# A change to a kernel

A Trainium2 kernel in Tile. Each change is traced through the code before it is run; then its result is given, and at the end why.

## The inputs

From the reference program:

~~~python
D_MODEL = 1024
BATCH = 1
SEQ = 1024
DEPTH = 1
EXPAND = 2
D_INNER = EXPAND * D_MODEL
D_CONV = D_INNER // 2
D_RET = D_INNER - D_CONV
RET_HEADS = 4
RET_QK_DIM = 256
RET_V_DIM = D_RET // RET_HEADS
CONV_WIDTH = 31
CHUNK = 128
ROPE_BASE = 10000.0
NORM_EPS = 1e-6
N_IN = 3 * D_CONV + 2 * RET_HEADS * RET_QK_DIM + 2 * D_RET
kernel_name = "hybrid_conformer_conv_retention_adaln"
_first_inputs = setup_inputs
_narrow_inputs = setup_inputs
_drawn_inputs = setup_inputs
def setup_inputs(seed: int = 0) -> dict:
    key = jax.random.key(seed)
    ks = jax.random.split(key, 16)
    f32 = jnp.float32
    nrm = lambda k, shape, s: jax.random.normal(k, shape, f32) * s
    return {
        "x": nrm(ks[0], (BATCH, SEQ, D_MODEL), 1.0),
        "c": nrm(ks[1], (BATCH, D_MODEL), 1.0),
        "ada_w": nrm(ks[2], (DEPTH, D_MODEL, 3 * D_MODEL), 0.5 * D_MODEL ** -0.5),
        "ada_b": nrm(ks[3], (DEPTH, 3 * D_MODEL), 0.02),
        "norm_g": 1.0 + nrm(ks[4], (DEPTH, D_MODEL), 0.02),
        "w_in": nrm(ks[5], (DEPTH, D_MODEL, N_IN), D_MODEL ** -0.5),
        "conv_w": nrm(ks[6], (DEPTH, CONV_WIDTH, D_CONV), CONV_WIDTH ** -0.5),
        "conv_b": nrm(ks[7], (DEPTH, D_CONV), 0.02),
        "conv_ln_g": 1.0 + nrm(ks[8], (DEPTH, D_CONV), 0.02),
        "conv_ln_b": nrm(ks[9], (DEPTH, D_CONV), 0.02),
        "conv_pw": nrm(ks[10], (DEPTH, D_CONV, D_CONV), D_CONV ** -0.5),
        "ret_gn_g": 1.0 + nrm(ks[11], (DEPTH, D_RET), 0.02),
        "ret_gn_b": nrm(ks[12], (DEPTH, D_RET), 0.02),
        "w_out": nrm(ks[13], (DEPTH, D_INNER, D_MODEL), D_INNER ** -0.5),
        "final_g": 1.0 + nrm(ks[14], (D_MODEL,), 0.02),
    }
def setup_inputs(seed=0):
    import zlib
    import numpy as np
    out = dict(_first_inputs(seed))
    spreads = {}
    factors = {'ada_b': 3.791,
     'norm_g': 8.0,
     'conv_b': 27.429,
     'conv_ln_g': 41.248,
     'conv_ln_b': 39.522,
     'ret_gn_g': 27.845,
     'ret_gn_b': 27.975,
     'final_g': 8.34}
    for name, (base, spread) in spreads.items():
        noise = np.random.default_rng([zlib.crc32(name.encode()), seed]).standard_normal(out[name].shape)
        drawn = base * np.exp(spread * noise) if base else spread * noise
        out[name] = __import__('jax').numpy.asarray(drawn.astype(out[name].dtype))
    for name, factor in factors.items():
        out[name] = (out[name] * factor).astype(out[name].dtype)
    return out
def setup_inputs(seed=0):
    out = dict(_narrow_inputs(seed))
    wider = {'conv_ln_g': 4.64, 'conv_ln_b': 4.65, 'ret_gn_g': 4.6, 'ret_gn_b': 4.6, 'final_g': 3.26}
    for name, times in wider.items():
        mean = out[name].mean()
        out[name] = (mean + times * (out[name] - mean)).astype(out[name].dtype)
    return out
def setup_inputs(seed=0):
    import zlib
    import numpy as np
    out = dict(_drawn_inputs(seed))
    spreads = {}
    factors = {}
    for name, (base, spread) in spreads.items():
        noise = np.random.default_rng([zlib.crc32(name.encode()), seed]).standard_normal(out[name].shape)
        drawn = base * np.exp(spread * noise) if base else spread * noise
        out[name] = __import__('jax').numpy.asarray(drawn.astype(out[name].dtype))
    for name, factor in factors.items():
        out[name] = (out[name] * factor).astype(out[name].dtype)
    return out
~~~

## The kernel

This version passes the check below.

~~~python
from contextlib import ExitStack
import concourse.bass as bass
import concourse.tile as tile
from concourse import mybir
from concourse._compat import with_exitstack
F32 = mybir.dt.float32
F32R = mybir.dt.float32r
AF = mybir.ActivationFunctionType
ALU = mybir.AluOpType
P = 128
S = 1024
D = 1024
H = 4
KT = D // P
TT = S // P
CW = 31
PAD = CW - 1
EPS = 1e-6
TAPS_LATER = 3000
LOADS_EARLIER = 800
PAD_SW = 24
PAD_W = 88
CH = 256
NCH = S // CH
HALF = 512
EARLY = (8, 0, 9, 1)
HK = KT // 2
STD = (22, 23)
PAIRS = ([("b", 10, 11), ("a", 2, 3), ("q", 24, 25), ("b", 12, 13), ("a", 4, 5), ("k", 32, 33), ("b", 14, 15),
          ("a", 6, 7), ("q", 26, 27), ("r", 40, 41), ("k", 34, 35), ("r", 42, 43), ("q", 28, 29), ("g", 16, 17),
          ("k", 36, 37), ("r", 44, 45), ("q", 30, 31), ("r", 46, 47), ("k", 38, 39), ("g", 18, 19), ("g", 20, 21)])
V_C, V_SH, V_SC, V_NG, V_CB, V_LG, V_LB, V_GG, V_GB, V_CW = 0, 8, 16, 24, 32, 40, 48, 56, 64, 72
V_N = V_CW + KT * CW
K_G, K_G2, K_KD = 0, 2 * H, 4 * H
K_N = 6 * H
CHUNK_DECAY = [float((1.0 - 2.0 ** (-5.0 - h)) ** CH) for h in range(H)]
@with_exitstack
def hybrid_layer(ctx: ExitStack, tc: tile.TileContext, x, vec, c_row, ada_ss, ada_g, adab_g, w_e, w_s, w_p, w_v,
                 w_pw, w_out, final_g, cs, masks, kc, ident, out):
    nc = tc.nc
    SUB, ADD, MUL = ALU.subtract, ALU.add, ALU.mult
    const = ctx.enter_context(tc.tile_pool(name="const", bufs=1))
    big = ctx.enter_context(tc.tile_pool(name="big", bufs=1))
    dram = ctx.enter_context(tc.tile_pool(name="dram", bufs=1, space=bass.MemoryType.DRAM))
    mmp = ctx.enter_context(tc.tile_pool(name="mm", bufs=4, space=bass.MemoryType.PSUM))
    d_y = dram.tile([KT, P, S], F32, name="d_y")
    d_cg = dram.tile([KT, P, S], F32, name="d_cg")
    d_yr = dram.tile([KT, P, S], F32, name="d_yr")
    d_yc = dram.tile([KT, P, S], F32, name="d_yc")
    d_a = dram.tile([KT, P, S], F32, name="d_a")
    d_sg = dram.tile([KT, P, S], F32, name="d_sg")
    d_b12 = dram.tile([HK, P, HALF], F32, name="d_b12")
    d_qk = dram.tile([2, H, P, 2, S], F32, name="d_qk")
    d_v = dram.tile([2, P, TT, HALF], F32, name="d_v")
    def split(hi, lo, src, eng=None):
        nc.scalar.copy(hi, src)
        (eng or nc.vector).tensor_tensor(lo, src, hi.bitcast(F32), op=SUB)
    def load_w(src, shape, name, pool, eng=None):
        raw = pool.tile(shape, F32, tag="raw", name=f"raw_{name}", bufs=2)
        nc.sync.dma_start(raw, src)
        hi = pool.tile(shape, F32R, tag="hi", name=f"hi_{name}")
        lo = pool.tile(shape, F32R, tag="lo", name=f"lo_{name}")
        split(hi, lo, raw, eng)
        return hi, lo
    def mm3(ps, lh, ll, rh, rl, start, stop, more=False):
        nc.tensor.matmul(ps, lh, rh, start=start, stop=False, skip_group_check=more)
        nc.tensor.matmul(ps, lh, rl, start=False, stop=False, skip_group_check=more)
        nc.tensor.matmul(ps, ll, rh, start=False, stop=stop, skip_group_check=more)
    def unit(wh, wl, rh, rl, name, halves_first=False, pool=None, tag="mm"):
        ps = [(pool or mmp).tile([P, HALF], F32, tag=tag, name=f"ps_{name}_{i}") for i in range(2)]
        order = [(k, i) for k in range(KT) for i in range(2)]
        if halves_first:
            order.sort(key=lambda o: o[1])
        for k, i in order:
            sl = slice(i * HALF, (i + 1) * HALF)
            mm3(ps[i], wh[:, k], wl[:, k], rh[k][:, sl], rl[k][:, sl], k == 0, k == KT - 1)
        return ps
    vec_t = const.tile([P, V_N], F32, name="vec_t")
    ident_t = const.tile([P, P], F32, name="ident_t")
    kc_t = const.tile([P, K_N], F32, name="kc_t")
    ones_t = const.tile([P, P], F32, name="ones_t")
    nc.vector.memset(ones_t, 1.0)
    mhalf = const.tile([P, 8], F32, name="mhalf")
    nc.vector.memset(mhalf, -0.5)
    cact = const.tile([P, KT], F32, name="cact")
    shift = const.tile([P, KT], F32, name="shift")
    gsc = const.tile([P, KT], F32, name="gsc")
    ysum = const.tile([P, S], F32, name="ysum")
    def col(base, k):
        return vec_t[:, base + k:base + k + 1]
    def bcast_rsqrt(pool, psp, sums, scale, n, rb):
        v = pool.tile([P, n], F32, tag="rs_v", name="rs_v")
        nc.vector.tensor_scalar(v, sums, scale, EPS, op0=MUL, op1=ADD)
        r = pool.tile([P, n], F32, tag="rs_r", name="rs_r")
        nc.gpsimd.tensor_tensor(r, v, mhalf[:, :n], op=ALU.pow)
        for j in range(n):
            dg = pool.tile([P, P], F32, tag="rs_d", name="rs_d", bufs=4)
            nc.vector.tensor_scalar(dg, ident_t, r[:, j:j + 1], None, op0=MUL)
            nc.tensor.matmul(rb[:, j * P:(j + 1) * P], ones_t, dg, start=True, stop=True)
    xts = [big.tile([P, D], F32, tag="big", name=f"xt{t}", bufs=17) for t in range(TT)]
    uh = [big.tile([P, S], F32R, tag="big", name=f"uh{k}", bufs=17) for k in range(KT)]
    ul = [big.tile([P, S], F32R, tag="big", name=f"ul{k}", bufs=17) for k in range(KT)]
    conv_ctx = ctx.enter_context(ExitStack())
    convp = conv_ctx.enter_context(tc.tile_pool(name="conv", bufs=2, side="right"))
    S1, S2 = slice(0, HALF), slice(HALF, S)
    head_ctx = ctx.enter_context(ExitStack())
    whp = head_ctx.enter_context(tc.tile_pool(name="wh", bufs=2))
    hp = head_ctx.enter_context(tc.tile_pool(name="head", bufs=1))
    xs_ctx = ctx.enter_context(ExitStack())
    xs_p = xs_ctx.enter_context(tc.tile_pool(name="xs", bufs=1, side="right"))
    xs_p.tile([P, PAD_SW], F32, name="pads")
    xs = xs_p.tile([P, KT, S], F32, name="xs")
    sw = xs_ctx.enter_context(tc.tile_pool(name="sw", bufs=2, side="right"))
    hps = head_ctx.enter_context(tc.tile_pool(name="headps", bufs=1, space=bass.MemoryType.PSUM))
    def head():
        cbc = hp.tile([P, D], F32, name="cbc")
        junk2 = hp.tile([P, D], mybir.dt.bfloat16, name="junk2")
        junk = hp.tile([P, D], mybir.dt.bfloat16, name="junk")
        scg = hp.tile([P, KT], F32, name="scg")
        def halves(i):
            return slice(i * HALF, (i + 1) * HALF)
        def load_mod(k):
            aw = hp.tile([P, 2, D], F32, tag="aw", name=f"aw{k}", bufs=3)
            nc.sync.dma_start(aw, ada_ss[k])
            return aw
        def load_we(k):
            raw = whp.tile([P, 4 * P], F32, tag="raw", name=f"wer{k}")
            nc.sync.dma_start(raw, w_e[k])
            hi = whp.tile([P, 4 * P], F32R, tag="hi", name=f"weh{k}")
            lo = whp.tile([P, 4 * P], F32R, tag="lo", name=f"wel{k}")
            nc.scalar.copy(hi, raw)
            nc.vector.tensor_tensor(lo, raw, hi.bitcast(F32), op=SUB)
            return hi, lo
        def load_x(t):
            nc.sync.dma_start(xts[t], x[t])
        def norm(t, xt_):
            ms = hp.tile([P, 1], F32, tag="ms", name=f"ms{t}", bufs=3)
            nc.scalar.activation(junk2, xt_, AF.Square, scale=D ** -0.5, accum_out=ms)
            nc.gpsimd.tensor_scalar(ms, ms, EPS, None, op0=ADD)
            nc.gpsimd.tensor_tensor(ms, ms, mhalf[:, 0:1], op=ALU.pow)
            nc.vector.tensor_scalar(xt_, xt_, ms, None, op0=MUL)
            for q in range(2):
                tp = hps.tile([P, 4, P], F32, tag=("paa", "pbb", "pcc", "pdd")[(2 * t + q) % 4], name=f"xp{t}{q}")
                for j in range(4):
                    k = 4 * q + j
                    nc.tensor.transpose(tp[:, j], xt_[:, k * P:(k + 1) * P], ident_t)
                dst = xs[:, 4 * q:4 * q + 4, t * P:(t + 1) * P]
                if q == 0 and t < 7:
                    nc.scalar.copy(dst, tp)
                else:
                    nc.vector.tensor_copy(dst, tp)
        def mod(k, aw):
            m = mg = hp.tile([P, 2], F32, tag="mod", name=f"mod{k}", bufs=2)
            for j in ((1,) if k == 0 else (0, 1)):
                nc.vector.scalar_tensor_tensor(junk, aw[:, j], 1.0, cbc, op0=MUL, op1=MUL, accum_out=m[:, j:j + 1])
            if k == 0:
                m = mmp.tile([P, 2], F32, tag="mm", name="mod0p")
                for c in range(KT):
                    nc.tensor.matmul(m[:, 0:1], aw[:, 0, c * P:(c + 1) * P], cact[:, c:c + 1],
                                     start=c == 0, stop=c == KT - 1)
            nc.scalar.activation(shift[:, k:k + 1], m[:, 0:1], AF.Identity, bias=col(V_SH, k))
            nc.scalar.activation(gsc[:, k:k + 1], mg[:, 1:2], AF.Identity, scale=col(V_NG, k), bias=scg[:, k:k + 1])
        def make_u(k, sl):
            g, b = gsc[:, k:k + 1], shift[:, k:k + 1]
            nc.scalar.activation(uh[k][:, sl], xs[:, k, sl], AF.Identity, scale=g, bias=b)
            nc.scalar.activation(xs[:, k, sl], xs[:, k, sl], AF.Identity, scale=g, bias=b)
            nc.vector.tensor_tensor(ul[k][:, sl], xs[:, k, sl], uh[k][:, sl].bitcast(F32), op=SUB)
        crow = const.tile([1, D], F32, tag="sig", name="crow")
        nc.sync.dma_start(crow, c_row)
        nc.scalar.activation(crow, crow, AF.Silu)
        nc.sync.dma_start(ident_t, ident)
        for t in range(TT):
            load_x(t)
            if t == 1:
                nc.sync.dma_start(vec_t, vec)
                nc.scalar.activation(cact, vec_t[:, V_C:V_C + KT], AF.Silu)
        aw = load_mod(0)
        we = load_we(0)
        for i in range(2):
            cp = hps.tile([P, HALF], F32, tag=("pcc", "pdd")[i], name=f"cp{i}")
            nc.tensor.matmul(cp, ones_t[0:1, :], crow[:, halves(i)], start=True, stop=True)
            nc.vector.tensor_copy(cbc[:, halves(i)], cp)
        nc.vector.tensor_scalar(scg, vec_t[:, V_SC:V_SC + KT], 1.0, None, op0=ADD)
        nc.vector.tensor_tensor(scg, scg, vec_t[:, V_NG:V_NG + KT], op=MUL)
        for t in range(4):
            norm(t, xts[t])
        mod(0, aw)
        make_u(0, halves(0))
        for t in range(4, TT):
            norm(t, xts[t])
        make_u(0, halves(1))
        ps = [[mmp.tile([P, HALF], F32, tag="mm", name=f"ps_e{n}{i}") for i in range(2)] for n in range(2)]
        ps += [[hps.tile([P, HALF], F32, tag=t, name=f"ps_{t}") for t in u] for u in (("pcc", "pbb"), ("paa", "pdd"))]
        def step(k, we, n, i):
            mm3(ps[n][i], we[0][:, n * P:(n + 1) * P], we[1][:, n * P:(n + 1) * P], uh[k][:, halves(i)],
                ul[k][:, halves(i)], k == 0, k == KT - 1)
        for i in range(2):
            for n in range(4):
                step(0, we, n, i)
        for k in range(1, KT):
            aw = load_mod(k)
            we = load_we(k)
            mod(k, aw)
            make_u(k, slice(0, S))
            for n in range(4):
                for i in range(2):
                    step(k, we, n, i)
        raw = hp.tile([P, len(STD), D], F32, tag="aw", name="raw_s", bufs=3)
        nc.sync.dma_start(raw, w_s)
        ws = []
        for j, n in enumerate(STD):
            hi = sw.tile([P, KT, P], F32R, tag="hi", name=f"hi_s{n}")
            lo = sw.tile([P, KT, P], F32R, tag="lo", name=f"lo_s{n}")
            split(hi, lo, raw[:, j].rearrange("p (k c) -> p k c", k=KT))
            ws.append((hi, lo))
        return ps, ws
    def conv_taps(m, ap=None, yp=None):
        with tc.high_priority(offset=-TAPS_LATER):
            if ap is None:
                ap = convp.tile([P, PAD + S], F32, tag="a", name=f"a{m}")
                nc.gpsimd.memset(ap[:, :PAD], 0.0)
                nc.sync.dma_start(ap[:, PAD:], d_a[m])
            y = convp.tile([P, S], F32, tag="y", name=f"y{m}", bufs=1)
            acc = y if yp is None else yp.tile([P, S], F32, tag="y", name=f"yp{m}")
            nc.scalar.activation(acc, ap[:, 0:S], AF.Identity, scale=col(V_CW, m * CW), bias=col(V_CB, m))
            for j in range(1, CW):
                nc.vector.scalar_tensor_tensor(acc, ap[:, j:j + S], col(V_CW, m * CW + j), acc, op0=MUL, op1=ADD)
            if yp is not None:
                nc.scalar.copy(y, acc)
            (nc.gpsimd if yp is None else nc.sync).dma_start(d_y[m], y)
            if m == 0:
                nc.gpsimd.tensor_copy(ysum, y)
            else:
                nc.gpsimd.tensor_tensor(ysum, ysum, y, op=ADD)
    def conv_early(m, ps):
        sg = const.tile([P, S], F32, tag="sig", name=f"sig{m}")
        for i in range(2):
            nc.scalar.activation(sg[:, i * HALF:(i + 1) * HALF], ps[0][i], AF.Sigmoid)
        ap = convp.tile([P, PAD + S], F32, tag="a", name=f"a{m}")
        nc.gpsimd.memset(ap[:, :PAD], 0.0)
        for i in range(2):
            sl = slice(i * HALF, (i + 1) * HALF)
            nc.vector.tensor_tensor(ap[:, PAD + i * HALF:PAD + (i + 1) * HALF], ps[1][i], sg[:, sl], op=MUL)
        return ap
    def values_ps(t, ws, name):
        ps = mmp.tile([P, HALF], F32, tag="mm", name=f"ps_{name}{t}")
        sl = slice(t * P, (t + 1) * P)
        for k in range(KT):
            mm3(ps, uh[k][:, sl], ul[k][:, sl], *ws[k], k == 0, k == KT - 1)
        return ps
    def values_out(g, t, vs, eng):
        eng.dma_start(d_v[g, :, t:t + vs.shape[1]], vs)
    early, w_std = head()
    nc.sync.dma_start(kc_t, kc)
    a_early = [conv_early(0, early[:2]), conv_early(1, early[2:])]
    head_ctx.close()
    one_ctx = ctx.enter_context(ExitStack())
    early_p = one_ctx.enter_context(tc.tile_pool(name="early", bufs=1, reuse_waits="tile"))
    pools = {"a": early_p}
    for tag, dt, bufs in (("rawa", F32, 3), ("rawb", F32, 3), ("sum", F32, 3), ("pha", F32R, 2), ("pla", F32R, 2)):
        early_p.tile([P, HK, P], dt, tag=tag, name=f"first_{tag}", bufs=bufs)
    tpool = one_ctx.enter_context(tc.tile_pool(name="t", bufs=1, reuse_waits="tile"))
    th = {i: tpool.tile([P, HK, HALF], F32R, name=f"th{i}") for i in (2, 3, 4)}
    tl = {i: tpool.tile([P, HK, HALF], F32R, name=f"tl{i}") for i in (2, 3, 4)}
    for k in range(HK):
        x11, x12, x21, x22 = xs[:, k, S1], xs[:, k, S2], xs[:, k + HK, S1], xs[:, k + HK, S2]
        nc.sync.dma_start(d_b12[k], x12)
        nc.vector.tensor_tensor(x11, x12, x11, op=SUB)
        nc.vector.tensor_tensor(x12, x22, x12, op=SUB)
        nc.vector.tensor_tensor(x22, x22, x11, op=SUB)
        nc.vector.tensor_tensor(x21, x21, x22, op=SUB)
        split(th[2][:, k], tl[2][:, k], x22)
        split(th[3][:, k], tl[3][:, k], x12)
        split(th[4][:, k], tl[4][:, k], x21)
    def parts(pools, src, p, n):
        tag, bufs = ("a", 2) if n in ("11", "12") else ("b", 5)
        hi = pools[tag].tile([P, HK, P], F32R, tag="ph" + tag, name=f"ph{p}_{n}", bufs=bufs)
        lo = pools[tag].tile([P, HK, P], F32R, tag="pl" + tag, name=f"pl{p}_{n}", bufs=bufs)
        nc.scalar.copy(hi, src)
        nc.gpsimd.tensor_tensor(lo, src, hi.bitcast(F32), op=SUB)
        return hi, lo
    def blocks(p, pools):
        raw = {}
        for i, b in enumerate(("11", "12", "21", "22")):
            raw[b] = early_p.tile([P, HK, P], F32, tag="rawa" if i < 2 else "rawb", name=f"pr{p}_{b}", bufs=3)
            nc.sync.dma_start(raw[b], w_p[p, i])
        def sum_(n, a, b, op, out=None):
            out = early_p.tile([P, HK, P], F32, tag="sum", name=f"sm{p}_{n}", bufs=3) if out is None else out
            nc.gpsimd.tensor_tensor(out, a, b, op=op)
            return out
        o = {"11": parts(pools, raw["11"], p, "11"), "12": parts(pools, raw["12"], p, "12")}
        s3 = sum_("s3", raw["11"], raw["21"], SUB)
        s1 = sum_("s1", raw["21"], raw["22"], ADD, raw["21"])
        s2 = sum_("s2", s1, raw["11"], SUB)
        yield o, {"s2": s2, "s1": s1, "s3": s3, "22": raw["22"]}
        s4 = sum_("s4", raw["12"], s2, SUB)
        yield s4
    first_blocks = blocks(0, pools)
    first_parts = next(first_blocks)
    def gate_out(n, ps):
        cg = const.tile([P, S], F32, tag="sig", name=f"cg{n}")
        for i in range(2):
            nc.scalar.activation(cg[:, i * HALF:(i + 1) * HALF], ps[i], AF.Silu)
        nc.scalar.dma_start(d_cg[n - 16], cg)
    for j, n in enumerate(STD):
        ps = unit(*w_std[j], uh, ul, f"s{n}")
        if j == 0:
            gate_out(n, ps)
    for k in range(HK):
        split(uh[k][:, S2], ul[k][:, S2], xs[:, k, S1])
    xs_ctx.close()
    with tc.tile_pool(name="one", bufs=1, reuse_waits="tile") as op_, \
            tc.tile_pool(name="oneps", bufs=1, space=bass.MemoryType.PSUM) as ops:
        pools["b"] = op_
        def operands(p):
            g = first_blocks if p == 0 else blocks(p, pools)
            o, rest = first_parts if p == 0 else next(g)
            if p == 0:
                gate_out(n, ps)
            for b in ("s2", "s1", "s3"):
                o[b] = parts(pools, rest[b], p, b)
            o["s4"] = parts(pools, next(g), p, "s4")
            o["22"] = parts(pools, rest["22"], p, "22")
            return o
        for m in range(2):
            conv_taps(m, a_early[m], ops)
        def quarter(j):
            def of(k):
                if j == "11":
                    return uh[k][:, S1], ul[k][:, S1]
                if j == "21":
                    return uh[k + HK][:, S1], ul[k + HK][:, S1]
                if j == "22":
                    return uh[k + HK][:, S2], ul[k + HK][:, S2]
                if j == "t1":
                    return uh[k][:, S2], ul[k][:, S2]
                i = int(j[1])
                return th[i][:, k], tl[i][:, k]
            return of
        def product(ps, op, j, start, stop):
            mv = quarter(j)
            for k in range(HK):
                rh, rl = mv(k)
                mm3(ps, op[0][:, k], op[1][:, k], rh, rl, start and k == 0, k == HK - 1, not start or not stop)
        sigs = {}
        cs_t = op_.tile([P, 2, S], F32, name="cs_t")
        turned = {}
        def rotary(which, m, i, src, n):
            sl = slice(i * HALF, (i + 1) * HALF)
            cos, sin = cs_t[:, 0, sl], cs_t[:, 1, sl]
            key = (m // 2, i)
            if key not in turned:
                dst = op_.tile([P, 2, HALF], F32, tag="ro", name=f"ro{n}", bufs=2)
                t = op_.tile([P, HALF], F32, tag="sn", name=f"rt{n}", bufs=5)
                nc.vector.tensor_tensor(dst[:, m % 2], src, cos, op=MUL)
                nc.vector.tensor_tensor(t, src, sin, op=MUL)
                turned[key] = dst, t
                return
            dst, t = turned.pop(key)
            if m % 2:
                nc.vector.tensor_tensor(dst[:, 1], src, cos, op=MUL)
                nc.vector.tensor_tensor(src, src, sin, op=MUL)
                nc.vector.tensor_tensor(dst[:, 0], dst[:, 0], src, op=SUB)
                nc.vector.tensor_tensor(dst[:, 1], dst[:, 1], t, op=ADD)
            else:
                nc.vector.tensor_tensor(dst[:, 0], src, cos, op=MUL)
                nc.vector.tensor_tensor(src, src, sin, op=MUL)
                nc.vector.tensor_tensor(dst[:, 1], dst[:, 1], src, op=ADD)
                nc.vector.tensor_tensor(dst[:, 0], dst[:, 0], t, op=SUB)
            nc.sync.dma_start(d_qk["qk".index(which), (m - 24) // 2 % H][:, :, sl], dst)
        def consume(kind, m, i, src, n):
            sl = slice(i * HALF, (i + 1) * HALF)
            if kind in "qk":
                rotary(kind, m, i, src, n)
                return
            if kind == "a":
                sg = sigs.pop((m, i))
                nc.vector.tensor_tensor(sg, src, sg, op=MUL)
                nc.sync.dma_start(d_a[m][:, sl], sg)
                return
            dst = op_.tile([P, HALF], F32, tag="sg" if kind == "b" else "sn", name=f"o{n}", bufs=4 if kind == "b" else 5)
            nc.scalar.activation(dst, src, AF.Sigmoid if kind == "b" else AF.Silu)
            if kind == "b":
                sigs[m - 8, i] = dst
            else:
                nc.sync.dma_start((d_sg[m - 40] if kind == "r" else d_cg[m - 16])[:, sl], dst)
        def snap(ps, n):
            sn = op_.tile([P, HALF], F32, tag="sn", name=f"sn{n}", bufs=5)
            nc.scalar.copy(sn, ps)
            return sn
        def pair(p, kind, m1, m2):
            o = operands(p)
            a = mmp.tile([P, HALF], F32, tag="mm", name=f"pa{p}")
            product(a, o["11"], "11", True, False)
            c1 = snap(a, f"{p}c")
            d = mmp.tile([P, HALF], F32, tag="mm", name=f"pd{p}")
            product(d, o["12"], "21", True, True)
            nc.vector.tensor_tensor(d, d, c1, op=ADD)
            consume(kind, m1, 0, d, f"{p}11")
            yield
            product(a, o["s2"], "t2", False, False)
            u2 = snap(a, f"{p}u2")
            b = ops.tile([P, HALF], F32, tag="b", name=f"pb{p}", bufs=2)
            product(b, o["s1"], "t1", True, False)
            c5 = snap(b, f"{p}c5")
            product(a, o["s3"], "t3", False, False)
            nc.vector.tensor_tensor(c5, a, c5, op=ADD)
            consume(kind, m2, 1, c5, f"{p}22")
            yield
            product(a, o["22"], "t4", False, True)
            consume(kind, m2, 0, a, f"{p}21")
            product(b, o["s4"], "22", False, True)
            nc.vector.tensor_tensor(b, b, u2, op=ADD)
            consume(kind, m1, 1, b, f"{p}12")
            yield
        last = None
        for p in range(len(PAIRS) + 1):
            now = pair(p, *PAIRS[p]) if p < len(PAIRS) else None
            if now is not None:
                next(now)
            if p == 0:
                nc.sync.dma_start(cs_t, cs)
            if last is not None:
                next(last)
                kind, *ms = PAIRS[p - 1]
                for m in ms if kind == "a" else ():
                    conv_taps(m, None, ops if m < KT - 1 else None)
            if now is not None:
                next(now)
            last = now
        for k in range(HK):
            x12 = op_.tile([P, HALF], F32, tag="sn", name=f"x12_{k}", bufs=5)
            nc.sync.dma_start(x12, d_b12[k])
            split(uh[k][:, S2], ul[k][:, S2], x12)
        ws = []
        for k in range(KT):
            raw = early_p.tile([P, HALF], F32, tag="raw" + "ab"[k % 2], name=f"wv0{k}", bufs=3)
            nc.sync.dma_start(raw, w_v[0, k // 2][:, k % 2])
            hi, lo = (t[:, k % HK] for t in ((th[2], tl[2]), (th[3], th[4]))[k // HK])
            split(hi, lo, raw, nc.gpsimd)
            ws.append((hi, lo))
        for t in range(0, TT, 2):
            vs = op_.tile([P, 2, HALF], F32, tag="ro", name=f"vs0{t}", bufs=2)
            for i in range(2):
                ps = values_ps(t + i, ws, "v0")
                if t + 2 < TT:
                    nc.scalar.copy(vs[:, i], ps)
                else:
                    nc.vector.tensor_copy(vs[:, i], ps)
            values_out(0, t, vs, nc.gpsimd)
    one_ctx.close()
    conv_ctx.close()
    pad_p = ctx.enter_context(tc.tile_pool(name="pad", bufs=1, side="right"))
    pad_p.tile([P, PAD_W], F32, name="padw")
    wpool = ctx.enter_context(tc.tile_pool(name="w", bufs=4, side="right", reuse_waits="tile"))
    fo = ctx.enter_context(tc.tile_pool(name="fo", bufs=1, side="right", reuse_waits="tile"))
    with tc.tile_pool(name="ret", bufs=1, reuse_waits="tile") as rp, \
            tc.tile_pool(name="retps", bufs=1, space=bass.MemoryType.PSUM) as rps:
        for tag, n, dt, bufs in (("mask", 3 * P, F32, 1), ("q", HALF, F32, 2), ("k", HALF, F32, 2), ("v", HALF, F32, 2),
                                 ("sg", HALF, F32, 2), ("vch", HALF, F32R, 2), ("vcl", HALF, F32R, 2),
                                 ("vs", HALF, F32, 3), ("state", HALF, F32, 1), ("sth", HALF, F32R, 2),
                                 ("stl", HALF, F32R, 2), ("ob", HALF, F32, 2), ("rn", CH, F32, 2), ("yn", CH, F32, 2),
                                 ("sh", 3 * P, F32R, 2), ("sl", 3 * P, F32R, 2), ("sm", 3 * P, F32, 1),
                                 ("gap", P, F32, 1), ("ktl", HALF, F32R, 2)):
            rp.tile([P, n], dt, tag=tag, name=f"first_{tag}", bufs=bufs)
        def ln_squares():
            negmu = const.tile([P, S], F32, tag="sig", name="negmu")
            for i in range(2):
                sl = slice(i * HALF, (i + 1) * HALF)
                mu = mmp.tile([P, HALF], F32, tag="mm", name=f"mu{i}")
                nc.tensor.matmul(mu, ones_t, ysum[:, sl], start=True, stop=True)
                nc.scalar.mul(negmu[:, sl], mu, -1.0 / D)
            for m in range(KT):
                yt = fo.tile([P, S], F32, tag="yt", name=f"ys{m}", bufs=2)
                nc.sync.dma_start(yt, d_y[m])
                nc.vector.tensor_tensor(yt, yt, negmu, op=ADD)
                nc.sync.dma_start(d_y[m], yt)
                if m == 0:
                    nc.scalar.activation(ysum, yt, AF.Square)
                else:
                    sq = fo.tile([P, S], F32, tag="xh", name=f"sq{m}", bufs=2)
                    nc.scalar.activation(sq, yt, AF.Square)
                    nc.vector.tensor_tensor(ysum, ysum, sq, op=ADD)
        def ln_scale():
            var = mmp.tile([P, TT], F32, tag="mm", name="var")
            for t in range(TT):
                nc.tensor.matmul(var[:, t:t + 1], ysum[:, t * P:(t + 1) * P], ones_t[:, 0:1], start=True, stop=True)
            rstd = const.tile([P, TT], F32, name="rstd")
            nc.vector.tensor_scalar(rstd, var, 1.0 / D, EPS, op0=MUL, op1=ADD)
            nc.gpsimd.tensor_tensor(rstd, rstd, mhalf, op=ALU.pow)
            rbs = const.tile([P, S], F32, tag="sig", name="rbs")
            for i in range(2):
                rb = mmp.tile([P, HALF], F32, tag="mm", name=f"rb{i}")
                for j in range(4):
                    dg = fo.tile([P, P], F32, tag="rs_d", name=f"rs_d{i}{j}", bufs=4)
                    nc.vector.tensor_scalar(dg, ident_t, rstd[:, 4 * i + j:4 * i + j + 1], None, op0=MUL)
                    nc.tensor.matmul(rb[:, j * P:(j + 1) * P], ones_t, dg, start=True, stop=True)
                nc.scalar.copy(rbs[:, i * HALF:(i + 1) * HALF], rb)
            return rbs
        w_v1 = []
        def values(ts):
            if not w_v1:
                for j in range(4):
                    hi, lo = load_w(w_v[1, j], [P, 2, HALF], f"v1{j}", wpool)
                    w_v1.extend((hi[:, i], lo[:, i]) for i in range(2))
            for t in ts:
                vs = rp.tile([P, 1, HALF], F32, tag="vs", name=f"vs{t}", bufs=3)
                nc.scalar.copy(vs[:, 0], values_ps(t, w_v1, "v1"))
                values_out(1, t, vs, nc.scalar)
        def retention(h):
            state = st_h = st_l = None
            mask_t = rp.tile([P, 3 * P], F32, tag="mask", name=f"mask{h}")
            with tc.high_priority(offset=LOADS_EARLIER):
                nc.sync.dma_start(mask_t, masks[:, h])
            for c in range(NCH):
                ts = slice(c * CH, (c + 1) * CH)
                n = f"{h}{c}"
                def chunk(tag, src):
                    hi = rp.tile([P, 2, CH], F32R, tag=tag + "h", name=f"{tag}h{n}", bufs=2)
                    lo = rp.tile([P, 2, CH], F32R, tag=tag + "l", name=f"{tag}l{n}", bufs=2)
                    split(hi, lo, src)
                    return hi, lo
                def load_c(tag, src):
                    t = rp.tile([P, 2, CH], F32, tag=tag, name=f"{tag}{n}", bufs=2)
                    with tc.high_priority(offset=LOADS_EARLIER):
                        nc.sync.dma_start(t, src)
                    return t
                q, k = (load_c("qk"[i], d_qk[i, h][:, :, ts]) for i in range(2))
                sg = load_c("sg", d_sg[2 * h:2 * h + 2, :, ts].rearrange("d p s -> p d s"))
                vh, vl = chunk("vc", load_c("v", d_v[h // 2, :, 2 * c:2 * c + 2, h % 2 * 2 * P:(h % 2 + 1) * 2 * P]))
                if c < NCH - 1:
                    kth = rp.tile([P, 2, 2 * P], F32R, tag="kth", name=f"kth{n}", bufs=2)
                    ktl = rp.tile([P, 2, 2 * P], F32R, tag="ktl", name=f"ktl{n}", bufs=2)
                    kps = rps.tile([P, 2, 2 * P], F32, tag="up", name=f"kp{n}")
                    for j in range(2):
                        kp = kps[:, j]
                        for d in range(2):
                            nc.tensor.transpose(kp[:, d * P:(d + 1) * P],
                                                k[:, d, j * P:(j + 1) * P], ident_t)
                        kd = kc_t[:, K_KD + 2 * h + j:K_KD + 2 * h + j + 1]
                        nc.scalar.activation(kth[:, j], kp, AF.Copy, scale=kd)
                        nc.vector.scalar_tensor_tensor(ktl[:, j], kp, kd, kth[:, j].bitcast(F32), op0=MUL, op1=SUB)
                kh, kl = chunk("kc", k)
                qh, ql = chunk("qc", q)
                sp = rps.tile([P, 3 * P], F32, tag="sp", name=f"sp{n}")
                for d in range(2):
                    mm3(sp[:, 0:CH], kh[:, d, 0:P], kl[:, d, 0:P], qh[:, d], ql[:, d], d == 0, d == 1)
                for d in range(2):
                    mm3(sp[:, CH:CH + P], kh[:, d, P:CH], kl[:, d, P:CH], qh[:, d, P:CH], ql[:, d, P:CH],
                        d == 0, d == 1)
                sm = rp.tile([P, 3 * P], F32, tag="sm", name=f"sm{n}")
                nc.vector.tensor_tensor(sm, sp, mask_t, op=MUL)
                sh = rp.tile([P, 3 * P], F32R, tag="sh", name=f"sh{n}", bufs=2)
                sl_ = rp.tile([P, 3 * P], F32R, tag="sl", name=f"sl{n}", bufs=2)
                split(sh, sl_, sm)
                op = rps.tile([P, 2, 2 * P], F32, tag="op", name=f"op{n}")
                mm3(op[:, 0], sh[:, 0:P], sl_[:, 0:P], vh[:, 0], vl[:, 0], True, False)
                mm3(op[:, 1], sh[:, P:CH], sl_[:, P:CH], vh[:, 0], vl[:, 0], False, False)
                mm3(op[:, 1], sh[:, CH:CH + P], sl_[:, CH:CH + P], vh[:, 1], vl[:, 1], False, c == 0)
                if c > 0:
                    for i in range(2):
                        for d in range(2):
                            mm3(op[:, i], qh[:, d, i * P:(i + 1) * P], ql[:, d, i * P:(i + 1) * P],
                                st_h[:, d], st_l[:, d], False, i == 1 and d == 1)
                if c < NCH - 1:
                    up = rps.tile([P, 2, 2 * P], F32, tag="up", name=f"up{n}")
                    for d in range(2):
                        for j in range(2):
                            mm3(up[:, d], kth[:, j, d * P:(d + 1) * P], ktl[:, j, d * P:(d + 1) * P],
                                vh[:, j], vl[:, j], j == 0, j == 1)
                    if c == 0:
                        state = rp.tile([P, 2, 2 * P], F32, tag="state", name=f"state{h}")
                        nc.vector.tensor_copy(state, up)
                    else:
                        nc.vector.scalar_tensor_tensor(state, state, CHUNK_DECAY[h], up, op0=MUL, op1=ADD)
                    st_h = rp.tile([P, 2, 2 * P], F32R, tag="sth", name=f"sth{n}", bufs=2)
                    st_l = rp.tile([P, 2, 2 * P], F32R, tag="stl", name=f"stl{n}", bufs=2)
                    split(st_h, st_l, state)
                ob = rp.tile([P, 2, 2 * P], F32, tag="ob", name=f"ob{n}", bufs=2)
                nc.scalar.copy(ob, op)
                st6 = rp.tile([P, 2, 6], F32, tag="st6", name=f"st6{n}", bufs=2)
                mv = rp.tile([P, 2, 2], F32, tag="mv", name=f"mv{n}", bufs=2)
                for i in range(2):
                    nc.vector.bn_stats(st6[:, i], ob[:, i])
                    nc.vector.bn_aggr(mv[:, i], st6[:, i])
                rs = rp.tile([P, 2], F32, tag="rs", name=f"rs{n}", bufs=2)
                nb = rp.tile([P, 2], F32, tag="nb", name=f"nb{n}", bufs=2)
                nc.gpsimd.tensor_tensor(rs, mv[:, :, 1], kc_t[:, K_G2 + 2 * h:K_G2 + 2 * h + 2], op=MUL)
                nc.gpsimd.tensor_scalar(rs, rs, EPS, None, op0=ADD)
                nc.gpsimd.tensor_tensor(rs, rs, mhalf[:, :2], op=ALU.pow)
                nc.gpsimd.tensor_tensor(rs, rs, kc_t[:, K_G + 2 * h:K_G + 2 * h + 2], op=MUL)
                nc.vector.scalar_tensor_tensor(nb, mv[:, :, 0], -1.0, rs, op0=MUL, op1=MUL)
                tp = rps.tile([P, 2, CH], F32, tag="tr", name=f"tp{n}")
                for i in range(2):
                    rn = rp.tile([P, 2 * P], F32, tag="rn", name=f"rn{n}{i}", bufs=2)
                    nc.scalar.activation(rn, ob[:, i], AF.Identity, scale=rs[:, i:i + 1], bias=nb[:, i:i + 1])
                    for d in range(2):
                        nc.tensor.transpose(tp[:, d, i * P:(i + 1) * P], rn[:, d * P:(d + 1) * P], ident_t)
                for d in range(2):
                    yn = rp.tile([P, CH], F32, tag="yn", name=f"yn{n}{d}", bufs=2)
                    nc.scalar.activation(yn, tp[:, d], AF.Identity, scale=col(V_GG, 2 * h + d),
                                         bias=col(V_GB, 2 * h + d))
                    nc.vector.tensor_tensor(sg[:, d], sg[:, d], yn, op=MUL)
                (nc.gpsimd if h == H - 1 else nc.sync).dma_start(d_yr[2 * h:2 * h + 2, :, ts].rearrange("d p s -> p d s"), sg)
        def norm_z(m):
            yt = fo.tile([P, S], F32, tag="yt", name=f"yt{m}", bufs=2)
            nc.sync.dma_start(yt, d_y[m])
            nc.vector.tensor_tensor(yt, yt, rbs, op=MUL)
            nc.scalar.activation(yt, yt, AF.Silu, scale=col(V_LG, m), bias=col(V_LB, m))
            hi = big.tile([P, S], F32R, tag="big", name=f"zh{m}", bufs=17)
            lo = big.tile([P, S], F32R, tag="big", name=f"zl{m}", bufs=17)
            split(hi, lo, yt)
            return hi, lo
        zh, zl = [None] * KT, [None] * KT
        for h in range(H):
            retention(h)
            if h == 0:
                ln_squares()
            if h < 2:
                values(range(h * HK, (h + 1) * HK))
            if h == 1:
                rbs = ln_scale()
                for m in range(KT):
                    zh[m], zl[m] = norm_z(m)
    def pointwise(m):
        ps = unit(*load_w(w_pw[m], [P, KT, P], f"pw{m}", wpool), zh, zl, f"pw{m}")
        cg = fo.tile([P, S], F32, tag="xh", name=f"cgl{m}", bufs=2)
        nc.sync.dma_start(cg, d_cg[m])
        for i in range(2):
            sl = slice(i * HALF, (i + 1) * HALF)
            nc.vector.tensor_tensor(cg[:, sl], ps[i], cg[:, sl], op=MUL)
        nc.sync.dma_start(d_yc[m], cg)
    gate = const.tile([P, D], F32, name="gate")
    def gate_step(k):
        raw = fo.tile([P, D], F32, tag="yt", name=f"ag{k}", bufs=2)
        nc.sync.dma_start(raw, ada_g[k])
        if k == 0:
            nc.vector.tensor_scalar(gate, raw, cact[:, 0:1], None, op0=MUL)
        else:
            nc.vector.scalar_tensor_tensor(gate, raw, cact[:, k:k + 1], gate, op0=MUL, op1=ADD)
    with tc.tile_pool(name="fin", bufs=1, reuse_waits="tile") as fp, \
            tc.tile_pool(name="finps", bufs=4, space=bass.MemoryType.PSUM) as fps:
        for m in range(KT):
            pointwise(m)
        def load_r(f, pool, tag, bufs):
            raw = fp.tile([P, D], F32, tag="rw", name=f"wo{f}", bufs=2)
            nc.sync.dma_start(raw, w_out[f])
            hi = pool.tile([P, D], F32R, tag=tag, name=f"woh{f}", bufs=bufs)
            lo = pool.tile([P, D], F32R, tag=tag, name=f"wol{f}", bufs=bufs)
            split(hi, lo, raw)
            return hi, lo
        def load_y(src, t, n):
            return load_w(src[:, :, t * P:(t + 1) * P].rearrange("f p s -> p f s"), [P, KT, P], f"{n}{t}", wpool)
        w_r = [load_r(KT + f, fp, "r2", 16) for f in range(KT)]
        fgt = fp.tile([P, D], F32, name="fgt")
        nc.sync.dma_start(fgt, final_g.broadcast_to([P, D]))
        def accumulate(ps, w, y, sl, start):
            for k in range(KT):
                mm3(ps, y[0][:, k], y[1][:, k], w[k][0][:, sl], w[k][1][:, sl], start and k == 0,
                    not start and k == KT - 1)
        def both(t):
            return [fps.tile([P, HALF], F32, tag="o", name=f"ps_o{t}_{i}") for i in range(2)]
        def half(ps, w, y, start):
            for k in range(KT):
                for i in range(2):
                    sl = slice(i * HALF, (i + 1) * HALF)
                    mm3(ps[i], y[0][:, k], y[1][:, k], w[k][0][:, sl], w[k][1][:, sl], start and k == 0,
                        not start and k == KT - 1)
        def finish(t, parts):
            h1 = fo.tile([P, D], F32, tag="xh", name=f"h1{t}", bufs=2)
            nc.sync.dma_start(h1, x[t])
            sq2 = fp.tile([P, 4], F32, tag="sq2", name=f"sq2_{t}", bufs=2)
            r = fp.tile([P, 1], F32, tag="fr", name=f"fr{t}", bufs=2)
            last = t == TT - 1
            for i, (ps, sl) in enumerate(parts):
                n = sl.stop - sl.start
                g = fp.tile([P, HALF], F32, tag="t2", name=f"g{t}{i}", bufs=2)
                nc.vector.tensor_tensor(g[:, :n], ps(), gate[:, sl], op=MUL)
                nc.vector.tensor_tensor(h1[:, sl], h1[:, sl], g[:, :n], op=ADD)
                nc.scalar.activation(g[:, :n], h1[:, sl], AF.Square, scale=D ** -0.5, accum_out=sq2[:, i:i + 1])
                if last and i < 2:
                    nc.vector.tensor_tensor(h1[:, sl], h1[:, sl], fgt[:, sl], op=MUL)
                if last and i == 1:
                    nc.vector.scalar_tensor_tensor(sq2[:, 3:4], sq2[:, 0:1], EPS, sq2[:, 1:2], op0=ADD, op1=ADD)
            if not last:
                nc.vector.scalar_tensor_tensor(r, sq2[:, 0:1], EPS, sq2[:, 1:2], op0=ADD, op1=ADD)
                nc.gpsimd.tensor_tensor(r, r, mhalf[:, 0:1], op=ALU.pow)
                nc.vector.scalar_tensor_tensor(h1, h1, r, fgt, op0=MUL, op1=MUL)
                nc.sync.dma_start(out[t], h1)
                return
            cuts = [sl for _, sl in parts]
            nc.gpsimd.tensor_tensor(r, sq2[:, 3:4], sq2[:, 2:3], op=ADD)
            nc.gpsimd.tensor_tensor(r, r, mhalf[:, 0:1], op=ALU.pow)
            nc.scalar.activation(h1[:, cuts[0]], h1[:, cuts[0]], AF.Copy, scale=r)
            nc.scalar.dma_start(out[t, :, cuts[0]], h1[:, cuts[0]])
            nc.vector.scalar_tensor_tensor(h1[:, cuts[2]], h1[:, cuts[2]], r, fgt[:, cuts[2]], op0=MUL, op1=MUL)
            nc.vector.tensor_scalar(h1[:, cuts[1]], h1[:, cuts[1]], r, None, op0=MUL)
            nc.sync.dma_start(out[t, :, HALF:D], h1[:, HALF:D])
        halves2 = [slice(0, HALF), slice(HALF, D)]
        first = []
        for t in range(2):
            ps = both(t)
            half(ps, w_r, load_y(d_yr, t, "yr"), True)
            first.append(ps)
        w_c = [load_r(f, big, "big", 17) for f in range(KT)]
        for t in range(TT - 1):
            if t < 2:
                ps = first[t]
            else:
                ps = both(t)
                half(ps, w_r, load_y(d_yr, t, "yr"), True)
            half(ps, w_c, load_y(d_yc, t, "yc"), False)
            if t == 0:
                for k in range(KT):
                    gate_step(k)
                agb = fo.tile([P, D], F32, tag="yt", name="agb", bufs=2)
                nc.sync.dma_start(agb, adab_g.broadcast_to([P, D]))
                for i in range(2):
                    sl = slice(i * HALF, (i + 1) * HALF)
                    gp = mmp.tile([P, HALF], F32, tag="mm", name=f"gp{i}")
                    nc.tensor.matmul(gp, ones_t, gate[:, sl], start=True, stop=True)
                    nc.vector.tensor_tensor(gate[:, sl], gp, agb[:, sl], op=ADD)
            finish(t, [(lambda q=q: q, sl) for q, sl in zip(ps, halves2)])
        t = TT - 1
        yr, yc = load_y(d_yr, t, "yr"), load_y(d_yc, t, "yc")
        def part(sl, i):
            def of():
                ps = fps.tile([P, HALF], F32, tag="o", name=f"ps_ol_{i}")[:, :sl.stop - sl.start]
                accumulate(ps, w_r, yr, sl, True)
                accumulate(ps, w_c, yc, sl, False)
                return ps
            return of
        cuts = [slice(0, HALF), slice(HALF, HALF + CH), slice(HALF + CH, D)]
        finish(t, [(part(sl, i), sl) for i, sl in enumerate(cuts)])
def _layout(inp):
    import numpy as np
    def a(n):
        return np.asarray(inp[n])
    c = np.ascontiguousarray
    x = a("x")[0]
    ada_w, ada_b = a("ada_w")[0], a("ada_b")[0]
    w_in, w_out = a("w_in")[0], a("w_out")[0]
    conv_w = a("conv_w")[0]
    def cols(v):
        return v.reshape(KT, P).T
    vec = np.concatenate(
        [cols(a("c")[0]), cols(ada_b[:D]), cols(ada_b[D:2 * D]), cols(a("norm_g")[0]), cols(a("conv_b")[0]),
         cols(a("conv_ln_g")[0]), cols(a("conv_ln_b")[0]), cols(a("ret_gn_g")[0]), cols(a("ret_gn_b")[0]),
         conv_w.reshape(CW, KT, P).transpose(2, 1, 0).reshape(P, KT * CW)], axis=1)
    def mtiles(w):
        n = w.shape[1] // P
        return w.reshape(KT, P, n, P).transpose(2, 1, 0, 3)
    w_m = mtiles(np.concatenate([w_in[:, :5 * D], w_in[:, 6 * D:]], axis=1))
    w_v = w_in[:, 5 * D:6 * D].reshape(4, 2, P, 2, HALF).transpose(3, 0, 2, 1, 4)
    ada_ss = c(ada_w[:, :2 * D].reshape(D, 2, KT, P).transpose(2, 3, 1, 0))
    ada_ss[0, :, 0] = ada_w[:, :P].reshape(KT, P, P).transpose(1, 0, 2).reshape(P, D)
    f4 = np.float32
    inv = (f4(1.0) / np.power(f4(10000.0), np.linspace(0.0, 1.0, P, dtype=f4))).astype(f4)
    theta = (np.arange(S, dtype=f4)[None, :] * inv[:, None]).astype(np.float64)
    cs = np.stack([np.cos(theta), np.sin(theta)], axis=1).astype(f4)
    masks = np.zeros((P, H, 3 * P))
    kc = np.zeros((P, K_N))
    p = np.arange(P)
    for h in range(H):
        g = 1.0 - 2.0 ** (-5.0 - h)
        i = np.arange(CH)
        masks[:, h, :CH] = np.where(i[None, :] >= p[:, None], g ** -(p[:, None] + 1.0) / 16.0, 0.0)
        masks[:, h, CH:] = np.where(p[None, :] >= p[:, None], g ** -(p[:, None] + P + 1.0) / 16.0, 0.0)
        for b in range(2):
            kc[:, K_G + 2 * h + b] = g ** (p + b * P + 1.0)
            kc[:, K_G2 + 2 * h + b] = g ** (2.0 * (p + b * P + 1.0))
            kc[:, K_KD + 2 * h + b] = g ** (CH - 1.0 - p - b * P) / 16.0
    return {
        "x": c(x.reshape(TT, P, D)),
        "vec": c(vec),
        "c_row": c(a("c")),
        "ada_ss": ada_ss,
        "ada_g": c(ada_w[:, 2 * D:].reshape(KT, P, D)),
        "adab_g": c(ada_b[2 * D:].reshape(1, D)),
        "w_e": c(np.stack([w_m[n] for n in EARLY], axis=2).transpose(1, 0, 2, 3).reshape(KT, P, 4 * P)),
        "w_p": c(np.stack([[w_m[n][:, j:j + HK] for n in ms for j in (0, HK)] for _, *ms in PAIRS])),
        "w_s": c(np.stack([w_m[n].reshape(P, D) for n in STD], axis=1)),
        "w_v": c(w_v),
        "w_pw": c(mtiles(a("conv_pw")[0])),
        "w_out": c(w_out.reshape(2 * KT, P, D)),
        "final_g": c(a("final_g").reshape(1, D)),
        "cs": c(cs),
        "masks": c(masks.astype(f4)),
        "kc": c(kc.astype(f4)),
        "ident": np.eye(P, dtype=f4),
    }
def kernel(**inputs):
    import numpy as _np
    import concourse.bacc as _bacc
    import concourse.tile as _tile
    from concourse import mybir as _mybir
    from concourse.bass_utils import run_bass_kernel_spmd as _run
    nc = _bacc.Bacc("TRN2", target_bir_lowering=False, num_devices=1, dynamic_dma_scratch_size=1024)
    arrays = _layout(inputs)
    args = {}
    for name, arr in arrays.items():
        args[name] = nc.dram_tensor(name, arr.shape, _mybir.dt.from_np(arr.dtype), kind="ExternalInput").ap()
    args["out"] = nc.dram_tensor("out", (TT, P, D), F32, kind="ExternalOutput").ap()
    with _tile.TileContext(nc, schedule_with_timeline_sim=True) as tc:
        hybrid_layer(tc, **args)
    r = _run(nc, [arrays], core_ids=[0])
    return r.results[0]["out"].reshape(1, S, D)
~~~

## The check

Each version is built for the chip and then run in the instruction-level simulator with its race detector on. The run must end, and the outputs must be finite and agree with the reference within bounds. A version can fail by a data race, a semaphore race, a deadlock, NaN or inf, wrong values, a read of memory that it has not written, or a refusal by the build. The simulator fills memory that was never written with NaN and refuses most reads of bytes that still belong to an earlier tile. Tile gives a tile its slot at its first write; tiles of one tag take their slots in the order in which the code first writes them, while other ready work may be reordered; a deadlock over slots is found when the kernel is built. The race detector takes semaphore waits and drains, with what follows from them, as order. Queue order serves between TensorE's matmuls and transposes, except in the row-tile case below; on another engine it does not order a compute instruction's write after an earlier compute instruction's read, whatever the distance. It also counts as data races, when nothing orders them, two engines on one PSUM bank and 32-partition quadrant, reads included; two matmuls from different row tiles of one tiling mode into one bank and quadrant; and two Pool instructions in which different Q7 cores both read or both write the same 16 partitions, the cores being counted from each operand's start partition. A wait on an engine's compute instruction covers its earlier compute instructions. Most reads of SBUF or PSUM bytes last written under another tensor's name are refused, padding included.

## Change 1, to the kernel above

~~~diff
--- before.py
+++ after.py
@@ -18,6 +18,7 @@
 EPS = 1e-6
 TAPS_LATER = 3000
 LOADS_EARLIER = 800
+AHEAD = 3
 PAD_SW = 24
 PAD_W = 88
 CH = 256
@@ -615,11 +616,13 @@
         for h in range(H):
             retention(h)
             if h == 0:
+                values(range(1))
                 ln_squares()
-            if h < 2:
-                values(range(h * HK, (h + 1) * HK))
+                values(range(1, HK))
             if h == 1:
+                values(range(HK, HK + 1))
                 rbs = ln_scale()
+                values(range(HK + 1, TT))
                 for m in range(KT):
                     zh[m], zl[m] = norm_z(m)
     def pointwise(m):
@@ -659,7 +662,8 @@
                 mm3(ps, y[0][:, k], y[1][:, k], w[k][0][:, sl], w[k][1][:, sl], start and k == 0,
                     not start and k == KT - 1)
         def both(t):
-            return [fps.tile([P, HALF], F32, tag="o", name=f"ps_o{t}_{i}") for i in range(2)]
+            pool, tag = (fps, "o") if t % 4 < 2 else (mmp, "mm")
+            return [pool.tile([P, HALF], F32, tag=tag, name=f"ps_o{t}_{i}") for i in range(2)]
         def half(ps, w, y, start):
             for k in range(KT):
                 for i in range(2):
@@ -698,13 +702,13 @@
             nc.sync.dma_start(out[t, :, HALF:D], h1[:, HALF:D])
         halves2 = [slice(0, HALF), slice(HALF, D)]
         first = []
-        for t in range(2):
+        for t in range(AHEAD):
             ps = both(t)
             half(ps, w_r, load_y(d_yr, t, "yr"), True)
             first.append(ps)
         w_c = [load_r(f, big, "big", 17) for f in range(KT)]
         for t in range(TT - 1):
-            if t < 2:
+            if t < AHEAD:
                 ps = first[t]
             else:
                 ps = both(t)
~~~

### Trace

**1. The diff, in order.**
- `AHEAD = 3` is a new module constant.
- In the head loop, `values(...)` is cut into four calls around `ln_squares` and `ln_scale`. These touch `mmp` tag "mm" (4 banks), wpool tags "raw", "hi" and "lo", `rp` tag "vs", and DRAM `d_v[1]`.
- `both(t)` picks `fps` tag "o" (4 bufs) or `mmp` tag "mm" (4 bufs) by `t % 4 < 2`.
- The `first` loop runs over 0, 1, 2 instead of 0, 1.
- The main loop takes `first[t]` for t < 3.

**2. Coverage of the values calls.** With HK = 4 and TT = 8, h=0 gives `range(1)` = {0}, then `range(1, HK)` = {1,2,3}. h=1 gives `range(HK, HK + 1)` = {4}, then `range(HK + 1, TT)` = {5,6,7}. Each of 0..7 occurs once. The readers of `d_v[1]` are `retention(2)` and `retention(3)` through `d_v[h // 2, ...]`, and both are traced after h=1 ends. All eight blocks are written by `values_out(1, t, vs, nc.scalar)` before the first such read, and Tile derives the wait from the DRAM tile's accesses.

**3. Is w_v1 present at the first call, and does it survive?** `if not w_v1` fires inside `values(range(1))`. Four `load_w` calls take all four "hi" and all four "lo" slots of wpool. They are held until t=7's matmuls. Does anything between need a wpool slot? `ln_squares` uses `fo` tags "yt" and "xh" and `const` tag "sig". `ln_scale` uses `fo` "rs_d" and `const`. `retention` uses `rp` and `rps`. The next wpool request is `load_w(w_pw[m], ...)` in `pointwise`, traced after the last values call. No holder waits behind a requester.

**4. Are uh and ul still the wanted data?** `values_ps` reads `uh[k][:, sl]` for all k. The S2 halves of k < 4 are restored from `d_b12` before the v0 pass and not rewritten later. The other change of owner is in `norm_z`, where `zh{m}` and `zl{m}` take tag "big" slots. Could a z tile take a slot of uh before t=7 reads it? The `for m in range(KT)` loop with `norm_z(m)` stands after `values(range(HK + 1, TT))`, so every read of uh and ul precedes in trace, and each release depends on all accessors.

**5. The "mm" tag in the retention phase.** The order of first writes is now v1_0, mu0, mu1, v1_1, v1_2, v1_3, v1_4, var, rb0, rb1, v1_5, v1_6, v1_7.
- First trip: v1_0, mu0, mu1 and v1_1 fit four slots. v1_2 needs a freed one, and v1_0 is released by `nc.scalar.copy(vs[:, 0], ...)`.
- Middle: var is released by the `tensor_scalar` into `rstd`, which needs only var. rb0 needs `dg`, built from `rstd` and `ident_t`, then is released by `nc.scalar.copy(rbs...)`.
- Last: v1_7 needs a slot among finished tiles.

A cycle would need mu or rb to depend on a later value tile. mu reads `ysum`, which comes from the convolution taps. var reads the squares in `ysum`. Neither reads `d_v` or `vs`. The values may be delayed behind the taps, as a matter of time only.

**6. "sig" and "vs".** `negmu` and `rbs` share the single "sig" slot. `negmu` is last read by the eighth add in `ln_squares`, traced before `ln_scale`. Values calls use no "sig" tile. "vs" has three bufs, each released by its outgoing DMA from the ACT queue, which for its data waits only for the copy. The ACT neighbours of the moved copies include squares, `nc.scalar.mul` and the `nc.scalar.copy(rbs...)`; none of these shares bytes with a `vs` tile.

**7. PSUM total in the final phase.** `mmp` has 4 banks and `finps` has 4, together 8, unchanged. A tile `[P, HALF]` F32 is 2048 bytes, one bank. No tile shares a bank with another live one.

**8. The `first` loop by hand.** t=0 takes o-slots A, B. t=1 takes C, D. t=2 has `2 % 4 < 2` false, so it takes two "mm" banks, M0 and M1. These follow pointwise's `ps_pw{m}` tiles, each released by the multiply into `cg`. Six banks hold open sums. The `load_y` sequence is yr0, yr1, yr2, then yc0 as the fourth "hi". yc1 needs yr0's slot, whose last reader is `half` for t=0, already traced. That order closes.

**9. Is there a bank for gp?** At t=0, `gp0` and `gp1` are requested from "mm" while `ps_o2_0` and `ps_o2_1` are live. That makes 2 + 2 = 4 banks, exactly the bufs. gp is read by the VectorE add into `gate` and released before `finish(0)`. `finish(0)` then reads `gate`, and ps0 is released. Nothing in gp's chain depends on ps2's release: `gate` comes from `ada_g` and `cact`, and `agb` from `adab_g`.

**10. Main loop.**
- t=1 finishes C and D, and t=2 finishes M0 and M1 with `w_c`.
- t=3 requests "mm". The gp banks are free after the gate adds.
- t=4 takes "o" from t=0, and t=5 takes "o" from t=1.
- t=6 takes "mm" from t=2, finished at its own trip.
- t=7 uses `part`, three tiles of "o" from slots of t=4 and t=5, both finished earlier in code.

No trip needs a bank whose release comes later in code.

**11. Do the open sums survive?** For t=2 the flags are `start and k == 0` once per bank, then `start=False` in the `w_c` pass. The PSUM page of the Trainium skill says that a start matmul clears bits over its own 2 KiB bank and written quadrants only. The intervening starts, gp0 and gp1 and other sums, sit in different banks. ps2's bits stay set, so its second pass adds. All operands use 128 contraction rows and 128 output rows, so no different row tiles meet.

**12. Indexing and data for t=2.** `first` has three entries and `if t < AHEAD` reads indices 0..2. `load_y(d_yr, 2, "yr")` reads columns 256..383 of `d_yr`, written by every `retention(h)` at c=1. Head 3 writes from the Pool queue, and the Tile dependency on the DRAM tile covers the read, as for t=0 and t=1. `w_c` is loaded after `first` and uses 16 of 17 "big" slots once zh and zl are released by `pointwise(7)`; the added `half` for t=2 reads none of them.

**13. Bank collisions between engines.** `finish` reads ps2 on VectorE from mm banks while TensorE may write other banks. Tile serialises accesses within a tensor and gives live tensors disjoint banks. Reuse of M0 and M1 at t=6 waits for the VectorE reads of `finish(2)`.

**14. Weighing.** No step found a missing writer, an overwritten sum or a slot cycle. The riskiest new access is the pair `ps_o2_*` held in "mm" across the gp matmuls. It is closed by the count of four bufs and by gp's release at `nc.vector.tensor_tensor(gate[:, sl], gp, agb[:, sl], op=ADD)`, which precedes t=3's request. The next is the placing of values 5..7, closed by `norm_z` staying behind them. The forecast is that the version builds, runs and agrees with the reference.

Verdict before the run: it passes the check (chance of passing: 94 in 100).

### Result

The version passed the check.

## Why change 1 passed

A near version deadlocked:

~~~text
DeadlockException: Deadlock detected!
Tile h12_7892 (needed by I-7893, InstDMACopy from kernel.py::675) is waiting for a slot of tag 'xh' of pool 'fo' (bufs=2); all of that tag's slots are held by h10_7752, h11_7822.
Tile gp0_7746 (needed by I-7747, InstMatmult from kernel.py::725) is waiting for a slot of tag 'mm' of pool 'mm' (bufs=4); all of that tag's slots are held by ps_o2_0_7506, ps_o2_1_7507, ps_o3_0_7562, ps_o3_1_7563.
Tile ps_o4_0_7978 (needed by I-7986, InstMatmult from kernel.py::67) is waiting for a slot of tag 'o' of pool 'finps' (bufs=4); all of that tag's slots are held by ps_o0_0_7394, ps_o0_1_7395, ps_o1_0_7450, ps_o1_1_7451.
[cut]
~~~

From that version to this one:

~~~diff
--- before.py
+++ after.py
@@ -19,5 +19,5 @@
 TAPS_LATER = 3000
 LOADS_EARLIER = 800
-AHEAD = 4
+AHEAD = 3
 PAD_SW = 24
 PAD_W = 88
~~~

The risky place is the "mm" tag of `mmp`, with four slots, across the gate matmuls. `both(t)` sends t=2 and t=3 to "mm". With `AHEAD = 3` only `ps_o2_0` and `ps_o2_1` are open when `gp0` and `gp1` are first written: 2 + 2 = 4, which equals `bufs=4`. The gp tiles are freed by `nc.vector.tensor_tensor(gate[:, sl], gp, agb[:, sl], op=ADD)`, which waits for no output sum. `ps_o3_*` then comes in the main loop, after `finish(2)`.

The near version, `AHEAD = 4`, also opened `ps_o3_0` and `ps_o3_1` first. The message shows "mm" held by exactly those four, with `gp0_7746` waiting. Their release is the multiply by `gate` in `finish`, and `gate` needs gp, so the wait closes a cycle. The other two lines follow from it. `h12` waits for `h10` and `h11`, and `ps_o4_0` for the four sums of t=0 and t=1, all of which need the finished gate.

The deciding rule comes from the code and the message: a slot is free only after its tile's last reader, and here that reader depends on the tile that asks for the slot. The near version gave no program, so nothing reached a chip.

The trace in hindsight. The forecast was right. Step 9 decided it: it counted `ps_o2_0`, `ps_o2_1`, `gp0` and `gp1` as four banks against four bufs, and showed that gp's chain runs from `ada_g`, `cact` and `adab_g`, so it never waits for ps2's release. Step 10's slot order for t=3 to t=7 recounts correctly, as do the mm order of step 5 and the eight banks of step 7. The pass settles in the simulator the doubts about the moved values calls and about the third sum left open between its two passes. How either behaves on a chip is not run.

To carry over. When more accumulations are opened ahead of time, count the slots of their tag at the first write of any tile of that tag whose result their release needs. One pair too many there closes a cycle.
